# A change to a kernel

A Trainium2 kernel in Tile. Each change is traced through the code before it is run; then its result is given, and at the end why.

## The inputs

From the reference program:

~~~python
D_MODEL = 1024
BATCH = 1
SEQ = 1024
DEPTH = 2
DEC_BATCH = 8
DEC_SEQ = 8
PAST_LEN = 8192
PAGE_SIZE = 128
N_MIXERS = 2
N_A_LAYERS = (DEPTH + 1) // 2
N_B_LAYERS = DEPTH // 2
D_RNN = D_MODEL
RG_BLOCKS = 16
RG_BW = D_RNN // RG_BLOCKS
CONV_W = 4
RG_C = 8.0
GLA_HEADS = 4
GLA_DK = D_MODEL // 2
GLA_DV = D_MODEL
GLA_HK = GLA_DK // GLA_HEADS
GLA_HV = GLA_DV // GLA_HEADS
GLA_RANK = 16
GLA_TAU = 16.0
GLA_CHUNK = 64
GLA_IN = 2 * GLA_DK + 2 * GLA_DV + GLA_RANK
N_MEM = 256
XA_HEADS = 4
XA_HD = D_MODEL // XA_HEADS
D_FF = 4 * D_MODEL
EPS = 1e-6
kernel_name = "hybrid_rglru_gla_memxattn_step"
~~~

The reference program's inputs, by name, type and shape:

~~~text
x_prompt: float32 [1, 1024, 1024]
x_sample: float32 [8, 8, 1024]
mem_prompt: float32 [1, 256, 1024]
state_rglru_h: float32 [1, 8, 1024]
state_rglru_conv: float32 [1, 8, 3, 1024]
state_gla_S: float32 [1, 8, 4, 128, 256]
cache_mem_k: float32 [2, 8, 256, 4, 256]
cache_mem_v: float32 [2, 8, 256, 4, 256]
norm_mix_g: float32 [2, 1024]
norm_xa_g: float32 [2, 1024]
norm_mem_g: float32 [2, 1024]
norm_mlp_g: float32 [2, 1024]
final_norm_g: float32 [1024]
rg_w_in: float32 [1, 1024, 2048]
rg_conv_w: float32 [1, 4, 1024]
rg_conv_b: float32 [1, 1024]
rg_w_a: float32 [1, 16, 64, 64]
rg_b_a: float32 [1, 1024]
rg_w_x: float32 [1, 16, 64, 64]
rg_b_x: float32 [1, 1024]
rg_lambda: float32 [1, 1024]
rg_w_out: float32 [1, 1024, 1024]
gla_w_in: float32 [1, 1024, 3088]
gla_w_a2: float32 [1, 16, 512]
gla_b_a: float32 [1, 512]
gla_norm_g: float32 [1, 256]
gla_w_out: float32 [1, 1024, 1024]
xa_wq: float32 [2, 1024, 1024]
xa_wk: float32 [2, 1024, 1024]
xa_wv: float32 [2, 1024, 1024]
xa_wo: float32 [2, 1024, 1024]
mlp_w1: float32 [2, 1024, 4096]
mlp_w2: float32 [2, 4096, 1024]
~~~

## The kernel

This version passes the check below. Parts that the changes do not touch are left out, as marked.

~~~python
import types
from contextlib import ExitStack
import concourse.bass as bass
import concourse.tile as tile
from concourse import mybir
from concourse.masks import make_identity
F32 = mybir.dt.float32
R32 = mybir.dt.float32r
U8 = mybir.dt.uint8
AF = mybir.ActivationFunctionType
OP = mybir.AluOpType
AX = mybir.AxisListType
# ... lines 13 to 23 stand in the diff
V_N = 51
UNITS = {"kv": 32, "rg": 24, "xa": 16, "ml": 64, "gl": 32}
def f32(ap):
    return ap.bitcast(F32)
def strided(ap, dims):
    return bass.AP(tensor=ap.tensor, offset=ap.offset, ap=[list(ap.ap[0])] + [list(d) for d in dims])
class Step:
    def __init__(self, tc, a, ctx):
# ... lines 32 to 36 left out
        self.hp = pool("hidden")
# ... lines 38 to 51 left out
    def pa(self):
        return self.ps("pa", 2)
    def pb(self):
        return self.ps("pb", 3)
    def pm(self):
        return self.ps("pm", 3)
    def small(self, tag, cols, bufs=4):
        return self.sp.tile([128, cols], F32, name=tag, tag=tag, bufs=bufs)
    def new_phase(self, name, more_raw=0):
        self.more_raw = more_raw
        self.phase_end += UNITS[name[:2]]
        if self.phase_stack is not None:
            self.phase_stack.close()
        self.phase_stack = ExitStack()
        self.ph = self.phase_stack.enter_context(self.tc.tile_pool(name=name, bufs=1))
    def t(self, tag, shape, dtype=F32, bufs=1):
        return self.ph.tile(shape, dtype, name=tag, tag=tag, bufs=bufs)
    def mm3(self, out, lh, ll, rh, rl, first, last):
        mm = self.nc.tensor.matmul
        mm(out, lh, rh, start=first, stop=False)
        mm(out, lh, rl, start=False, stop=False)
        mm(out, ll, rh, start=False, stop=last)
# ... lines 74 to 156 left out
    def get(self):
        out = []
        self.pump()
        for _ in range(2):
            n = self.n_get
            assert n in self.ready, (n, self.n_split, self.n_load)
            hi, lo = self.ready.pop(n)
            out.append((n, hi, lo))
            self.n_get += 1
        return out
# ... lines 167 to 170 left out
    def tick(self):
        due, rest = [], []
        for n, fn in self.defq:
            (due if n <= 1 else rest).append((n - 1, fn))
        self.defq = rest
        for _, fn in due:
            fn()
    def after(self, n, fn):
        self.defq.append((n, fn))
    def pop(self):
        if self.pend:
            self.pend.pop(0)()
            self.tick()
# ... lines 184 to 191 left out
    def gemm_in(self, us, c, banks=None):
# ... lines 193 to 204 left out
    def gemm_tok(self, us, c, t0, tw, out):
        for half, (_, hi, lo) in enumerate(us):
            hv, lv = (t.rearrange("p (k m) -> p k m", k=4) for t in (hi, lo))
            for kk in range(4):
                k = half * 4 + kk
                xs = slice(t0, t0 + tw)
                mm = self.nc.tensor.matmul
# ... lines 212 to 214 left out
    def gemm_out(self, us, hT, c, norm=None, last=False):
        nc, w = self.nc, WID[c]
        hh, hl = hT
        per = 512 // w
# ... lines 219 to 230 left out
        if last:
            self.free(us)
        if norm is not None:
            self.norm_end(c, norm)
    def queue_out(self, us, hT, c, norm):
        self.pend.append(lambda: self.gemm_out(us, hT, c, norm, c == NC - 1))
    def hidden(self):
        hh = self.hp.tile([128, 2, MAXW], R32, name="hh", tag="hh", bufs=2)
        hl = self.hp.tile([128, 2, MAXW], R32, name="hl", tag="hl", bufs=2)
        return hh, hl
    def norm_tile(self, c, m, norm):
        nc, w = self.nc, WID[c]
        x = self.x[c][:, m, :]
        if m == 0:
            self.acc[c] = self.sp.tile([128, MAXW], F32, name="acc", tag="acc", bufs=2)
            nc.scalar.activation(self.acc[c][:, :w], x, AF.Square)
        else:
            sq = self.sp.tile([128, MAXW], F32, name="sq", tag="sq", bufs=2)
# ... lines 249 to 253 left out
        else:
            nc.scalar.activation(self.xh[c][:, m, :], x, AF.Copy, scale=g)
            nc.vector.scalar_tensor_tensor(self.xl[c][:, m, :], x, g, f32(self.xh[c][:, m, :]),
                                           op0=OP.mult, op1=OP.subtract)
# ... lines 258 to 260 left out
    def inv_rms(self, out, ms, rows, cols):
        nc = self.nc
        t = self.small("irms", 4)
        r, cs = out[:rows], slice(0, cols)
        nc.scalar.activation(t[:rows, cs], ms, AF.Ln, bias=self.eps[:rows, :])
        nc.scalar.activation(r, t[:rows, cs], AF.Exp, scale=-0.5)
        u = self.small("irms2", 4)
        nc.vector.scalar_tensor_tensor(u[:rows, cs], ms, EPS, r, op0=OP.add, op1=OP.mult)
        nc.vector.tensor_mul(u[:rows, cs], u[:rows, cs], r)
        nc.vector.tensor_scalar(u[:rows, cs], u[:rows, cs], -0.5, 1.5, op0=OP.mult, op1=OP.add)
        nc.vector.tensor_mul(r, r, u[:rows, cs])
    def rstd_sum(self, c, norm):
        nc = self.nc
# ... lines 274 to 283 stand in the diff
        p = self.pm()
        for j, t0, tw in TILES[c]:
            nc.tensor.transpose(p[:, t0:t0 + tw], self.rtok[:tw, j:j + 1].to_broadcast([tw, 128]), self.ident[:tw, :tw])
        nc.scalar.copy(self.rstd[c], p[:, :w])
# ... lines 288 to 290 left out
    def finish(self, c):
        nc, w = self.nc, WID[c]
        for m in range(NK):
            x = self.x[c][:, m, :]
            (nc.vector if m % 4 else nc.gpsimd).tensor_mul(x, x, self.rstd[c])
            if m % 4 == 3:
                nc.sync.dma_start(self.a.yT[:, m - 3:m + 1, COL[c]:COL[c] + w], self.x[c][:, m - 3:m + 1, :])
# ... lines 298 to 302 left out
    def consts(self):
        nc, a, cp = self.nc, self.a, self.cp
        self.ident = cp.tile([128, 128], F32, name="ident")
        make_identity(nc, self.ident)
# ... lines 307 to 310 left out
        self.rtok = cp.tile([128, 9], F32, name="rtok")
# ... lines 312 to 314 left out
        self.x = [self.xp.tile([128, NK, WID[c]], F32, name=f"x{c}") for c in range(NC)]
        self.xh = [self.xp.tile([128, NK, WID[c]], R32, name=f"xh{c}") for c in range(NC)]
        self.xl = [self.xp.tile([128, NK, WID[c]], R32, name=f"xl{c}") for c in range(NC)]
        self.rstd = [self.xp.tile([128, WID[c]], F32, name=f"rstd{c}") for c in range(NC)]
        self.acc = [None] * NC
    def mem_kv(self):
        nc, a = self.nc, self.a
        self.new_phase("kv", 2)
# ... lines 323 to 326 left out
        hi = [self.t("mh", [128, NK, 256], R32), self.xh[NC - 1]]
        lo = [self.t("ml", [128, NK, 256], R32), self.xl[NC - 1]]
        def parts(l, k):
# ... lines 330 to 352 left out
        tiles = [(c, m) for c in range(NC) for m in range(NK)]
# ... lines 354 to 364 left out
        for l in range(2):
            for is_v in range(2):
                for h in range(4):
                    us = self.get()
# ... lines 369 to 372 left out
                    for half, (_, wh, wl) in enumerate(us):
                        hv, lv = (t.rearrange("p (k m) -> p k m", k=4) for t in (wh, wl))
                        for m in range(2):
                            sl = slice(m * 128, m * 128 + 128)
                            for kk in range(4):
# ... lines 378 to 380 left out
                                if is_v:
                                    mm = nc.tensor.matmul
# ... lines 383 to 398 left out
                    if l == 0:
                        parts(1, n - 1)
                    fill(2)
                    self.tick()
        fill(NK, NC)
    def load_x(self, c):
        nc, a = self.nc, self.a
        for m in range(0, NK, 4):
            nc.sync.dma_start(self.x[c][:, m:m + 4, :], a.xT[:, m:m + 4, COL[c]:COL[c] + WID[c]])
    def rg_consts(self):
# ... lines 409 to 412 left out
        self.hl_prev = t("hlprev")
        nc.scalar.activation(e, lam, AF.Abs)
        nc.scalar.activation(e, e, AF.Exp, scale=-1.0)
        nc.vector.tensor_scalar(s, e, 2.0, None, op0=OP.add)
        nc.vector.reciprocal(s, s)
        nc.vector.tensor_mul(s, s, e)
        nc.vector.tensor_mul(s2, s, s)
        nc.vector.tensor_scalar(p, s2, 1.0 / 17.0, None, op0=OP.mult)
        for n in (15.0, 13.0, 11.0, 9.0, 7.0, 5.0, 3.0):
            nc.vector.scalar_tensor_tensor(p, p, 1.0 / n, s2, op0=OP.add, op1=OP.mult)
        nc.vector.scalar_tensor_tensor(p, p, 1.0, s, op0=OP.add, op1=OP.mult)
        nc.vector.tensor_scalar(s, lam, -1.0, 0.0, op0=OP.mult, op1=OP.max)
        nc.vector.scalar_tensor_tensor(p, p, 2.0, s, op0=OP.mult, op1=OP.add)
        nc.vector.tensor_scalar(self.m8, p, -8.0, None, op0=OP.mult)
        nc.vector.tensor_scalar(self.p8, p, 8.0, None, op0=OP.mult)
        nc.vector.tensor_scalar(self.m16, p, -16.0, None, op0=OP.mult)
    def rg_gate_w(self, g):
        nc, a = self.nc, self.a
        hi = self.t("gwh", [128, 2, 2, 128], R32)
        lo = self.t("gwl", [128, 2, 2, 128], R32)
        for f in range(2):
            raw = self.sp.tile([128, MAXW], F32, name="gw", tag="sq", bufs=2)
            w = raw[:, :256].rearrange("p (q j) -> p q j", q=2)
            nc.gpsimd.memset(raw[:, :256], 0.0)
            for q, src in enumerate((a.rg_w_a[0], a.rg_w_x[0])):
                for s in range(2):
                    nc.sync.dma_start(w[s * 64:s * 64 + 64, q, s * 64:s * 64 + 64], src[4 * g + 2 * f + s])
            nc.scalar.copy(hi[:, f], w)
            nc.vector.tensor_sub(lo[:, f], w, f32(hi[:, f]))
# ... lines 442 to 448 stand in the diff
        def Y(us, us_o, g, c):
            p = self.gemm_in(us, c)
# ... lines 451 to 457 stand in the diff
            if (g, c) == (3, NC - 1):
                self.table(gelu)
            nc.vector.tensor_mul(z, z, xc.pop(c)[:, :, :w])
            hT = self.hidden()
            nc.scalar.copy(hT[0][:, :, :w], z)
            nc.vector.tensor_sub(hT[1][:, :, :w], z, f32(hT[0][:, :, :w]))
            self.queue_out(us_o, hT, c, next_norm if g == 3 else None)
        def X(us, g, c):
            self.need(c, V_MIX)
            p = self.gemm_in(us, c)
# ... lines 468 to 488 stand in the diff
                    parts.append((lambda j, sv=sv: sv[:, :, j:j + 8], xc[c][:, f, 256:320].rearrange("p (b t) -> p b t", b=8)))
                    nc.gpsimd.tensor_copy(self.stage[:, ff, 0:24].rearrange("p (b j) -> p b j", b=8), sv[:, :, 8:11])
                    nc.gpsimd.tensor_copy(self.stage[:, ff, 24:27], s[:, 256:259])
                todo.append((ff, parts))
            for ff, parts in todo:
                for src, dst in parts:
                    nc.vector.tensor_scalar(dst, src(0), self.vec[:, ff, V_CW:V_CW + 1], self.vec[:, ff, V_CB:V_CB + 1],
                                            op0=OP.mult, op1=OP.add)
                    for j in range(1, 4):
                        nc.vector.scalar_tensor_tensor(dst, src(j), self.vec[:, ff, V_CW + j:V_CW + j + 1], dst,
                                                       op0=OP.mult, op1=OP.add)
            ch = self.t("xch", [128, 2, MAXW], R32, 1)
            cl = self.t("xcl", [128, 2, MAXW], R32, 1)
            nc.scalar.copy(ch[:, :, :w], xc[c][:, :, :w])
            nc.vector.tensor_sub(cl[:, :, :w], xc[c][:, :, :w], f32(ch[:, :, :w]))
            xcs[c] = (ch, cl)
        def G(gw, g, c):
            w = WID[c]
            gh, gl = gw
            ch, cl = xcs.pop(c)
            h = xc[c][:, :, :w]
            r, i, e = (self.t(n, [128, 2, MAXW])[:, :, :w] for n in ("rt", "it", "et"))
            for f in range(2):
                for d, q, v in ((r, 0, V_BA), (i, 1, V_BX)):
                    p = self.pm()
                    self.mm3(p[:, :w], gh[:, f, q, :], gl[:, f, q, :], ch[:, f, :w], cl[:, f, :w], True, True)
                    nc.scalar.activation(d[:, f], p[:, :w], AF.Sigmoid, bias=self.vec[:, 2 * g + f, v:v + 1])
            nc.vector.tensor_mul(i, i, h)
            for f in range(2):
                sc = slice(2 * g + f, 2 * g + f + 1)
# ... lines 519 to 525 stand in the diff
            nc.vector.tensor_mul(i, i, r)
            if c == NC - 1:
                tmp = self.small("h0t", 16, 2).rearrange("p (f b) -> p f b", f=2)
                first = lambda t: t[:, :, 256:320].rearrange("p f (b t) -> p f b t", b=8)[:, :, :, 0]
                nc.vector.tensor_mul(tmp, first(e), self.vec[:, 2 * g:2 * g + 2, V_H0:V_H0 + 8])
                nc.vector.tensor_add(first(i), first(i), tmp)
                nc.vector.memset(first(e), 0.0)
            for f in range(2):
                ff = 2 * g + f
# ... lines 535 to 541 stand in the diff
                nc.gpsimd.tensor_copy(st[:, :, 27:35], h[:, :, 256:320].rearrange("p f (b t) -> p f b t", b=8)[:, :, :, 7])
        for g in range(4):
            us_x = self.get()
            us_o = []
            X(us_x, g, 0)
            gw = self.rg_gate_w(g)
            self.tick()
# ... lines 549 to 574 stand in the diff
        nc = self.nc
        norm = V_MLP + l
        self.new_phase(f"mlp{l}", 1)
        self.wide_out = True
        for g in range(16):
# ... lines 580 to 583 left out
            for c in range(NC):
                w = WID[c]
                self.need(c, norm)
                if ua is None:
                    ua = self.get()
# ... lines 589 to 592 left out
                hh, hl = self.hidden()
                r = self.t("r", [128, 2, MAXW], F32, 2)[:, :, :w]
                for f in range(2):
                    nc.vector.scalar_tensor_tensor(r[:, f], p[f][:, :w], 0.0, self.rstd[c], op0=OP.max, op1=OP.mult)
                nc.scalar.activation(r, r, AF.Square)
                nc.scalar.copy(hh[:, :, :w], r)
                nc.vector.tensor_sub(hl[:, :, :w], r, f32(hh[:, :, :w]))
                self.tick()
                self.pop()
                if c == 0:
                    ub = self.get()
                self.queue_out(ub, (hh, hl), c, next_norm if g == 15 else None)
# ... lines 605 to 611 stand in the diff
        def split(ch, cl, src):
# ... lines 613 to 619 stand in the diff
            raw = load(src)
            hi = self.t(tag + "h", [128, 2, 256], R32)
            lo = self.t(tag + "l", [128, 2, 256], R32)
            split(hi, lo, raw)
            return hi, lo
        def Q(h, c):
            if c == 0:
                st["uq"] = self.get()
            p = self.gemm_in(st["uq"], c)
# ... lines 629 to 683 stand in the diff
            for dt in range(2):
# ... lines 685 to 692 stand in the diff
        def vals4(h, o):
            return [load(a.cache_v[l, o * 4 + i, h]) for i in range(4)]
        def dot4(out, o, lhs, rhs):
# ... lines 696 to 699 left out
        def turn(src):
            p = self.pm()
            for s in range(2):
                for o in range(2):
                    nc.tensor.transpose(p[:, s * 256 + o * 128:s * 256 + o * 128 + 128], src[:, o, s * 128:s * 128 + 128],
                                        self.ident)
            return p.rearrange("p (s o c) -> p s o c", s=2, o=2)
        def sample_s(h, o, k4):
            if o == 0:
# ... lines 709 to 715 stand in the diff
            p = turn(P)
            pt = self.t("pt", [128, 2, 2, 128])
            nc.scalar.copy(pt, p)
# ... lines 719 to 726 stand in the diff
                split(view(hT[0]), view(hT[1]), p[:, s].rearrange("p o (i c) -> p o i c", i=4)[:, :, :, 0:8])
        items = [(h, c) for h in range(4) for c in range(NC)]
        st["k"] = load_split(a.mem_kT[l, 0], "k")
        self.need(0, norm)
        Q(0, 0)
        self.tick()
        self.pop()
        scores(0, 0)
        for n, (h, c) in enumerate(items):
# ... lines 736 to 742 left out
            if nxt:
                self.need(nxt[1], norm)
                Q(*nxt)
                self.tick()
            p_trans(h, c)
            if tail:
# ... lines 749 to 751 left out
                P = sample_p(h)
            else:
                self.pop()
            hT = p_v(h, c)
# ... lines 756 to 759 left out
            if tail:
                sample_v(h, P, hT)
                self.pop()
            if uo is None:
                uo = self.get()
            self.queue_out(uo, hT, c, next_norm if h == 3 else None)
    def gla(self, next_norm):
        nc, a = self.nc, self.a
        norm = V_MIX + 1
        self.new_phase("gla")
# ... lines 770 to 777 stand in the diff
        nc.gpsimd.affine_select(tri, ones, pattern=[[1, 128]], compare_op=OP.is_ge, fill=0.0, base=0, channel_multiplier=-1)
        nc.gpsimd.memset(tri[0:64, 64:128], 0.0)
        pmask = self.t("pmask", [128, 128], U8)
        nc.gpsimd.tensor_copy(pmask, tri)
# ... lines 782 to 795 stand in the diff
        awr = self.t("tt", [128, MAXW], F32, 2)[:, :128].rearrange("p (k m) -> p k m", k=NK)
        nc.sync.dma_start(awr, w_in[:, 3072:3088].rearrange("(k p) m -> p k m", p=128))
        awp = self.t("gs", [128, 256], R32, 3).rearrange("p (k m) -> p k m", k=NK)
        nc.scalar.copy(awp[:, :, 0:16], awr)
        nc.vector.tensor_sub(awp[:, :, 16:32], awr, f32(awp[:, :, 0:16]))
        vo = [self.t(f"vo{j}", [128, 256]) for j in range(9)]
        aT, Z, S, s0s = {}, {}, {}, {}
        ss = self.t("oss", [128, 9])
        ro = self.t("oro", [128, 9])
        ntok = self.t("ntok", [128, 9])
        def a_lo(c):
            w = WID[c]
            p = self.pm()
# ... lines 809 to 813 left out
            aT[c] = self.sp.tile([128, MAXW], F32, name="aT", tag=tag, bufs=2)[:32, :w]
            nc.vector.tensor_mul(aT[c], p[:32, :w], self.rstd[c][:32, :])
        def z_chain(h, c):
            w = WID[c]
            if c == 0:
                Z["w"] = wa2 = self.t("wa2", [32, 128], F32, 1)
                for i in range(2):
                    nc.sync.dma_start(wa2[i * 16:i * 16 + 16, :], a.gla_w_a2[0, :, h * 128:h * 128 + 128])
            wa2 = Z["w"]
            p = self.pm()
# ... lines 824 to 841 stand in the diff
                nc.scalar.activation(eg[:, g0:g0 + n], bv[:, :, L - 1], AF.Exp, scale=1.0 / 16.0)
            nc.scalar.activation(e[0][:, :w], bc, AF.Exp, scale=1.0 / 16.0)
            nc.scalar.activation(e[1][:, :w], bc, AF.Exp, scale=-1.0 / 16.0)
            nc.scalar.activation(e[2][:, :w], d[:, :w], AF.Exp, scale=1.0 / 16.0)
            Z[c] = (*e, eg)
        def V(us, h, c):
            for j, t0, tw in TILES[c]:
                p = self.pa()
                self.gemm_tok(us, c, t0, tw, p[:tw, :256])
                self.need_rstd(c, norm)
                nc.scalar.activation(vo[j][:tw, :], p[:tw, :256], AF.Copy, scale=self.rtok[:tw, j:j + 1])
            if c == NC - 1:
                self.free(us)
        def QK(us, h, c):
            w = WID[c]
            p = self.gemm_in(us, c, self.pb)
            if c == NC - 1:
                self.free(us)
            qi, ki, ke, _ = Z[c]
            t = self.t("tt", [128, MAXW], F32, 2)[:, :w]
            nc.vector.scalar_tensor_tensor(t, p[0][:, :w], 128.0 ** -0.5, self.rstd[c], op0=OP.mult, op1=OP.mult)
            nc.vector.tensor_mul(qi[:, :w], qi[:, :w], t)
            t = self.t("tt", [128, MAXW], F32, 2)[:, :w]
            nc.vector.tensor_mul(t, p[1][:, :w], self.rstd[c])
            nc.vector.tensor_mul(ki[:, :w], ki[:, :w], t)
            nc.vector.tensor_mul(ke[:, :w], ke[:, :w], t)
        def core_a(h, c):
            qi, ki, ke, _ = Z[c]
            pk, p = self.pm(), self.pm()
            kT = self.t("kT", [128, 3, 128], F32, 1)
            for i, (j, t0, tw) in enumerate(TILES[c]):
                nc.tensor.transpose(pk[:tw, i * 128:i * 128 + 128], ke[:, t0:t0 + tw], self.ident)
            for i, (j, t0, tw) in enumerate(TILES[c]):
# ... lines 875 to 881 stand in the diff
            return kT
        def o_done(j, tw, p):
# ... lines 884 to 900 stand in the diff
                    n = 2 * i + s
# ... lines 902 to 915 stand in the diff
                    s0 = s0s.pop(b)
                    km = self.t("km", [64, 2, 128], F32, 2)
                    nc.vector.tensor_mul(km, kT[:64, 2:3, :].to_broadcast([64, 2, 128]),
                                         blk[:, b:b + 2, None].to_broadcast([64, 2, 128]))
                    p = self.pm()
                    for i in range(2):
                        g = (b + i) // 4 * 32
                        nc.tensor.matmul(po[g:g + 32, :256], qm[:, b + i, :], s0[:, i, :], start=False, stop=(b + i) % 4 == 3)
                        nc.tensor.matmul(p[:, i * 256:i * 256 + 256], km[:, i, :], vo[8][:64, :], start=True, stop=True)
                    for i in range(2):
                        nc.vector.scalar_tensor_tensor(s0[:, i, :], s0[:, i, :], eg[:, 4 + b + i:5 + b + i],
                                                       p[:, i * 256:i * 256 + 256], op0=OP.mult, op1=OP.add)
                    nc.gpsimd.dma_start(a.S_sample[0, b:b + 2, h].rearrange("b k v -> k b v"), s0)
                o_done(8, 64, po)
        def G(us, h, c):
            out = []
            for j, t0, tw in TILES[c]:
                p = self.pa()
                self.gemm_tok(us, c, t0, tw, p[:tw, :256])
                gs = self.t("gs", [128, 256], F32, 3)
                nc.scalar.activation(gs[:tw], p[:tw, :256], AF.Exp, scale=ntok[:tw, j:j + 1])
                nc.scalar.activation(gs[:tw], gs[:tw], AF.Ln, bias=1.0)
                nc.scalar.activation(gs[:tw], gs[:tw], AF.Exp, scale=-1.0)
                nc.vector.scalar_tensor_tensor(gs[:tw], p[:tw, :256], self.rtok[:tw, j:j + 1], gs[:tw], op0=OP.mult, op1=OP.mult)
                out.append(gs)
            if c == NC - 1:
                self.free(us)
# ... lines 943 to 950 stand in the diff
            for gs, (j, t0, tw) in zip(gss, TILES[c]):
                nc.vector.scalar_tensor_tensor(vo[j][:tw], vo[j][:tw], ro[:tw, j:j + 1], gs[:tw], op0=OP.mult, op1=OP.mult)
        def T(us_o, h, c):
            w = WID[c]
            hT = self.hidden()
            for dt in range(2):
                p = self.pm()
                for j, t0, tw in TILES[c]:
                    nc.tensor.transpose(p[:, t0:t0 + tw], vo[j][:tw, dt * 128:dt * 128 + 128], self.ident[:tw, :tw])
                gn = self.vec[:, dt, V_GN:V_GN + 1]
                nc.scalar.activation(hT[0][:, dt, :w], p[:, :w], AF.Copy, scale=gn)
                nc.vector.scalar_tensor_tensor(hT[1][:, dt, :w], p[:, :w], gn, f32(hT[0][:, dt, :w]),
                                               op0=OP.mult, op1=OP.subtract)
            self.queue_out(us_o, hT, c, next_norm if h == 3 else None)
        for h in range(4):
            us = self.get()
            for c in range(NC):
                self.need(c, norm)
                V(us, h, c)
                self.tick()
                self.pop()
            if h == 0:
                for c in range(NC):
                    a_lo(c)
                nc.vector.tensor_scalar(ntok[:, 0:8], self.rtok[:, 0:8], -1.0, None, op0=OP.mult)
                nc.vector.tensor_scalar(ntok[:64, 8:9], self.rtok[:64, 8:9], -1.0, None, op0=OP.mult)
            S["cur"] = self.t("S", [128, 256], F32, 2)
            nc.gpsimd.memset(S["cur"], 0.0)
            z_chain(h, 0)
# ... lines 980 to 994 stand in the diff
                    uo.extend(self.get())
                    self.pop()
                gss = G(ug, h, c)
# ... lines 998 to 1007 stand in the diff
                    T(uo, h, c - 1)
            self.pop()
            T(uo, h, NC - 1)
    def run(self):
# ... lines 1012 to 1015 left out
        self.rg(V_XA)
# ... lines 1017 to 1021 left out
        while self.pend:
            self.pop()
        while self.defq:
            self.tick()
# ... lines 1026 to 1064 left out
    for name, shape in _OUTS:
# ... lines 1066 to 1076 left out
~~~

## The check

Each version is built for the chip and then run in the instruction-level simulator with its race detector on. The run must end, and the outputs must be finite and agree with the reference within bounds. A version can fail by a data race, a semaphore race, a deadlock, NaN or inf, wrong values, a read of memory that it has not written, or a refusal by the build. The simulator fills memory that was never written with NaN and refuses most reads of bytes that still belong to an earlier tile. Tile gives a tile its slot at its first write; tiles of one tag take their slots in the order in which the code first writes them, while other ready work may be reordered; a deadlock over slots is found when the kernel is built. The race detector takes semaphore waits and drains, with what follows from them, as order. Queue order serves between TensorE's matmuls and transposes, except in the row-tile case below; on another engine it does not order a compute instruction's write after an earlier compute instruction's read, whatever the distance. It also counts as data races, when nothing orders them, two engines on one PSUM bank and 32-partition quadrant, reads included; two matmuls from different row tiles of one tiling mode into one bank and quadrant; and two Pool instructions in which different Q7 cores both read or both write the same 16 partitions, the cores being counted from each operand's start partition. A wait on an engine's compute instruction covers its earlier compute instructions. Most reads of SBUF or PSUM bytes last written under another tensor's name are refused, padding included.

## Change 1, to the kernel above

~~~diff
--- before.py
+++ after.py
@@ -13,11 +13,13 @@
 D = 1024
 NK = D // 128
 EPS = 1e-6
-COL = [0, 256, 512, 768]
-WID = [256, 256, 256, 320]
+COL = [0, 384, 768]
+WID = [384, 384, 320]
+PRO = [384, 384, 256]
 NC = len(COL)
-TILES = [[(0, 0, 128), (1, 128, 128)], [(2, 0, 128), (3, 128, 128)], [(4, 0, 128), (5, 128, 128)],
+TILES = [[(0, 0, 128), (1, 128, 128), (2, 256, 128)], [(3, 0, 128), (4, 128, 128), (5, 256, 128)],
          [(6, 0, 128), (7, 128, 128), (8, 256, 64)]]
+PTILES = [[t for t in ts if t[2] == 128] for ts in TILES]
 MAXW = max(WID)
 V_MIX, V_XA, V_MEM, V_MLP, V_FIN = 0, 2, 4, 6, 8
 V_CW, V_CB, V_BA, V_BX, V_LAM, V_H0, V_CS, V_GB, V_GN = 9, 13, 14, 15, 16, 17, 25, 49, 50
@@ -274,10 +276,10 @@
         p = self.pm()
         for i, (j, t0, tw) in enumerate(TILES[c]):
             nc.tensor.matmul(p[:tw, i:i + 1], self.acc[c][:, t0:t0 + tw], self.ones, start=True, stop=True)
-        j0 = TILES[c][0][0]
-        self.inv_rms(self.rtok[:, j0:j0 + 2], p[:, 0:2], 128, 2)
+        j0, n = TILES[c][0][0], len(PTILES[c])
+        self.inv_rms(self.rtok[:, j0:j0 + n], p[:, 0:n], 128, n)
         if c == NC - 1:
-            self.inv_rms(self.rtok[:, 8:9], p[:64, 2:3], 64, 1)
+            self.inv_rms(self.rtok[:, 8:9], p[:64, n:n + 1], 64, 1)
         self.after(1, lambda: self.rstd_row(c, norm))
     def rstd_row(self, c, norm):
         nc, w = self.nc, WID[c]
@@ -442,7 +444,7 @@
         return hi, lo
     def rg(self, next_norm):
         nc, a = self.nc, self.a
-        self.new_phase("rg", 1)
+        self.new_phase("rg")
         halo = self.t("halo", [128, 2, 3])
         self.stage = self.t("stage", [128, NK, 36])
         xc, xcs = {}, {}
@@ -451,7 +453,7 @@
             if c == NC - 1:
                 self.free(us)
             w = WID[c]
-            z = self.t("gy", [128, 2, MAXW], F32, 2)[:, :, :w]
+            z = self.t("gy", [128, 2, MAXW])[:, :, :w]
             for f in range(2):
                 nc.vector.tensor_mul(z[:, f], p[f][:, :w], self.rstd[c])
             gelu = nc.scalar.activation(z, z, AF.Gelu_apprx_tanh)
@@ -468,21 +470,21 @@
             self.need_rstd(c, V_MIX)
             if c == NC - 1:
                 self.free(us)
-            w = WID[c]
-            xc[c] = self.t("xc", [128, 2, MAXW], F32, 3)
+            w, pw = WID[c], PRO[c]
+            xc[c] = self.t("xc", [128, 2, MAXW], F32, 2)
             todo = []
             for f in range(2):
                 ff = 2 * g + f
-                s = self.t("xs", [128, 3 + 256 + 88], F32, 2)
+                s = self.t("xs", [128, 3 + MAXW], F32, 2)
                 if c == 0:
                     nc.vector.memset(s[:, 0:3], 0.0)
                 else:
                     nc.gpsimd.tensor_copy(s[:, 0:3], halo[:, f, :])
-                nc.vector.tensor_mul(s[:, 3:259], p[f][:, :256], self.rstd[c][:, :256])
-                nc.gpsimd.tensor_copy(halo[:, f, :], s[:, 256:259])
-                parts = [(lambda j, s=s: s[:, j:j + 256], xc[c][:, f, :256])]
+                nc.vector.tensor_mul(s[:, 3:3 + pw], p[f][:, :pw], self.rstd[c][:, :pw])
+                nc.gpsimd.tensor_copy(halo[:, f, :], s[:, pw:pw + 3])
+                parts = [(lambda j, s=s: s[:, j:j + pw], xc[c][:, f, :pw])]
                 if c == NC - 1:
-                    sv = s[:, 259:].rearrange("p (b t) -> p b t", b=8)
+                    sv = s[:, 259:347].rearrange("p (b t) -> p b t", b=8)
                     nc.gpsimd.tensor_copy(sv[:, :, 0:3], self.vec[:, ff, V_CS:V_CS + 24].rearrange("p (b j) -> p b j", b=8))
                     nc.vector.tensor_mul(sv[:, :, 3:11], p[f][:, 256:320].rearrange("p (b t) -> p b t", b=8),
                                          self.rstd[c][:, 256:320].rearrange("p (b t) -> p b t", b=8))
@@ -519,7 +521,7 @@
                 nc.scalar.activation(e[:, f], r[:, f], AF.Exp, scale=self.m8[:, sc])
                 nc.scalar.activation(r[:, f], r[:, f], AF.Tanh, scale=self.p8[:, sc])
             for f in range(2):
-                q = self.t("q", [128, MAXW])[:, :w]
+                q = self.t("xs", [128, 3 + MAXW], F32, 2)[:, :w]
                 nc.scalar.activation(q, e[:, f], AF.Square)
                 nc.vector.scalar_tensor_tensor(r[:, f], q, 1.0, r[:, f], op0=OP.add, op1=OP.mult)
             nc.scalar.activation(r, r, AF.Sqrt)
@@ -535,7 +537,7 @@
                 nc.vector.tensor_tensor_scan(h[:, f], e[:, f], i[:, f], 0.0 if c == 0 else self.hl_prev[:, ff:ff + 1],
                                              OP.mult, OP.add)
             if c < NC - 1:
-                nc.gpsimd.tensor_copy(self.hl_prev[:, 2 * g:2 * g + 2], h[:, :, 255])
+                nc.gpsimd.tensor_copy(self.hl_prev[:, 2 * g:2 * g + 2], h[:, :, PRO[c] - 1])
             else:
                 st = self.stage[:, 2 * g:2 * g + 2, :]
                 nc.gpsimd.tensor_copy(st[:, :, 35], h[:, :, 255])
@@ -549,26 +551,20 @@
             self.pop()
             X(us_x, g, 1)
             self.tick()
+            self.pop()
             G(gw, g, 0)
             self.pop()
+            us_y = self.get()
+            Y(us_y, us_o, g, 0)
+            self.tick()
             X(us_x, g, 2)
             self.tick()
             G(gw, g, 1)
-            us_y = self.get()
-            Y(us_y, us_o, g, 0)
-            self.tick()
-            X(us_x, g, 3)
-            self.tick()
-            G(gw, g, 2)
             Y(us_y, us_o, g, 1)
             self.tick()
             us_o.extend(self.get())
-            G(gw, g, 3)
-            self.pop()
+            G(gw, g, 2)
             Y(us_y, us_o, g, 2)
-            self.tick()
-            self.pop()
-            Y(us_y, us_o, g, 3)
             self.tick()
         nc.gpsimd.dma_start(a.rg_state, self.stage)
     def mlp(self, l, next_norm):
@@ -605,7 +601,7 @@
     def xattn(self, l, next_norm):
         nc, a = self.nc, self.a
         norm = V_XA + l
-        self.new_phase(f"xa{l}", 1)
+        self.new_phase(f"xa{l}")
         qs = self.t("qs", [128, 2, 8, 32])
         nc.gpsimd.memset(qs, 0.0)
         st = {}
@@ -613,7 +609,7 @@
             nc.scalar.copy(ch, src)
             nc.vector.tensor_sub(cl, src, f32(ch))
         def load(src):
-            t = self.t("kvt", [128, 2, 256], F32, 7)
+            t = self.t("kvt", [128, 2, 256], F32, 6)
             nc.sync.dma_start(t, src.rearrange("(t p) c -> p t c", p=128))
             return t
         def load_split(src, tag):
@@ -629,55 +625,59 @@
             if c == NC - 1:
                 self.free(st["uq"])
             self.need_rstd(c, norm)
-            q = self.t("q", [128, 2, 256])
+            pw = PRO[c]
+            q = self.t("q", [128, 2, MAXW])[:, :, :pw]
             for f in range(2):
-                nc.vector.scalar_tensor_tensor(q[:, f, :], p[f][:, :256], 1.0 / 16.0, self.rstd[c][:, :256],
+                nc.vector.scalar_tensor_tensor(q[:, f, :], p[f][:, :pw], 1.0 / 16.0, self.rstd[c][:, :pw],
                                                op0=OP.mult, op1=OP.mult)
                 if c == NC - 1:
                     v8 = lambda ap: ap.rearrange("p (b t) -> p b t", b=8)
                     nc.vector.scalar_tensor_tensor(qs[:, f, :, 0:8], v8(p[f][:, 256:320]), 1.0 / 16.0,
                                                    v8(self.rstd[c][:, 256:320]), op0=OP.mult, op1=OP.mult)
-            qh = self.t("qh", [128, 2, 256], R32)
-            ql = self.t("ql", [128, 2, 256], R32)
+            qh = self.t("qh", [128, 2, MAXW], R32)[:, :, :pw]
+            ql = self.t("ql", [128, 2, MAXW], R32)[:, :, :pw]
             split(qh, ql, q)
             st["q"] = (qh, ql)
         def softmax(p, out):
             mx = self.small("mx", 2)
             sm = self.small("smx", 2)
-            pv = p.rearrange("p (t m) -> p t m", t=2)
-            nc.vector.tensor_reduce(mx, pv, AX.X, OP.max, negate=True)
-            for t in range(2):
+            n = out.shape[1]
+            pv = p[:, :n * 256].rearrange("p (t m) -> p t m", t=n)
+            nc.vector.tensor_reduce(mx[:, :n], pv, AX.X, OP.max, negate=True)
+            for t in range(n):
                 nc.scalar.activation(out[:, t, :], pv[:, t, :], AF.Exp, bias=mx[:, t:t + 1], accum_out=sm[:, t:t + 1])
-            nc.vector.reciprocal(sm, sm)
-            for t in range(2):
+            nc.vector.reciprocal(sm[:, :n], sm[:, :n])
+            for t in range(n):
                 nc.vector.tensor_scalar(out[:, t, :], out[:, t, :], sm[:, t:t + 1], None, op0=OP.mult)
         def scores(h, c):
             qh, ql = st["q"]
             kh, kl = st["k"]
-            p = self.pm()
-            for t in range(2):
-                o = p[:, t * 256:t * 256 + 256]
-                ts = slice(t * 128, t * 128 + 128)
-                for dt in range(2):
-                    mm = nc.tensor.matmul
-                    mm(o, qh[:, dt, ts], kh[:, dt, :], start=dt == 0, stop=False)
-                    mm(o, qh[:, dt, ts], kl[:, dt, :], start=False, stop=False)
-                    mm(o, ql[:, dt, ts], kh[:, dt, :], start=False, stop=dt == 1)
-            P = self.t("P", [128, 2, 256])
-            softmax(p, P)
+            n = PRO[c] // 128
+            P = self.t("P", [128, 3, 256])
+            for b in range(0, n, 2):
+                p = self.pm()
+                for t in range(b, min(b + 2, n)):
+                    o = p[:, (t - b) * 256:(t - b) * 256 + 256]
+                    ts = slice(t * 128, t * 128 + 128)
+                    for dt in range(2):
+                        mm = nc.tensor.matmul
+                        mm(o, qh[:, dt, ts], kh[:, dt, :], start=dt == 0, stop=False)
+                        mm(o, qh[:, dt, ts], kl[:, dt, :], start=False, stop=False)
+                        mm(o, ql[:, dt, ts], kh[:, dt, :], start=False, stop=dt == 1)
+                softmax(p, P[:, b:min(b + 2, n), :])
             st["P", c] = P
         def p_trans(h, c):
             P = st.pop(("P", c))
-            p = self.pm()
+            pw = PRO[c]
+            hh, hl = self.hidden()
             for mt in range(2):
-                for t in range(2):
-                    nc.tensor.transpose(p[:, mt * 256 + t * 128:mt * 256 + t * 128 + 128],
-                                        P[:, t, mt * 128:mt * 128 + 128], self.ident)
-            hh, hl = self.hidden()
-            pv = p.rearrange("p (a b) -> p a b", a=2)
-            split(hh[:, :, :256], hl[:, :, :256], pv)
+                p = self.pm()
+                for t in range(pw // 128):
+                    nc.tensor.transpose(p[:, t * 128:t * 128 + 128], P[:, t, mt * 128:mt * 128 + 128], self.ident)
+                split(hh[:, mt, :pw], hl[:, mt, :pw], p[:, :pw])
             st["PT"] = (hh, hl)
         def p_v(h, c):
+            pw = PRO[c]
             ph_, pl = st.pop("PT")
             vh, vl = st["v"]
             hT = self.hidden()
@@ -685,8 +685,8 @@
                 p = self.pm()
                 ds = slice(dt * 128, dt * 128 + 128)
                 for mt in range(2):
-                    self.mm3(p[:, :256], vh[:, mt, ds], vl[:, mt, ds], ph_[:, mt, :256], pl[:, mt, :256], mt == 0, mt == 1)
-                split(hT[0][:, dt, :256], hT[1][:, dt, :256], p[:, :256])
+                    self.mm3(p[:, :pw], vh[:, mt, ds], vl[:, mt, ds], ph_[:, mt, :pw], pl[:, mt, :pw], mt == 0, mt == 1)
+                split(hT[0][:, dt, :pw], hT[1][:, dt, :pw], p[:, :pw])
             return hT
         def keys4(h, o):
             return [load(a.cache_kT[l, o * 4 + i, h]) for i in range(4)]
@@ -709,7 +709,7 @@
                 st["s"] = self.pb()
             dot4(st["s"], o, lambda s, i: qs[:, s, o * 4 + i, :], k4)
         def sample_p(h):
-            P = self.t("P", [128, 2, 256])
+            P = self.t("P", [128, 3, 256])[:, 0:2, :]
             softmax(st.pop("s"), P)
             return P
         def sample_v(h, P, hT):
@@ -719,8 +719,8 @@
             so = self.pb()
             for o in range(2):
                 dot4(so, o, lambda s, i: pt[:, s, o, i * 32:i * 32 + 32], vals4(h, o))
-            ot = self.t("q", [128, 2, 256])
-            nc.vector.tensor_copy(ot.rearrange("p a b -> p (a b)"), so)
+            ot = self.t("q", [128, 2, MAXW])[:, :, 0:256]
+            nc.vector.tensor_copy(ot, so.rearrange("p (a b) -> p a b", a=2))
             p = turn(ot)
             for s in range(2):
                 view = lambda t: t[:, s, 256:320].rearrange("p (o i t) -> p o i t", o=2, i=4)
@@ -770,8 +770,10 @@
         w_in = a.gla_w_in[0]
         smask = self.t("smask", [128, MAXW])
         nc.gpsimd.memset(smask, 1.0)
-        nc.gpsimd.memset(smask[:, 0:256].rearrange("p (n t) -> p n t", t=64)[:, :, 0], 0.0)
-        nc.gpsimd.memset(smask[:, 256:320].rearrange("p (n t) -> p n t", t=8)[:, :, 0], 0.0)
+        nc.gpsimd.memset(smask.rearrange("p (n t) -> p n t", t=64)[:, :, 0], 0.0)
+        smask8 = self.t("smask8", [128, 64])
+        nc.gpsimd.memset(smask8, 1.0)
+        nc.gpsimd.memset(smask8.rearrange("p (n t) -> p n t", t=8)[:, :, 0], 0.0)
         ones = self.t("tt", [128, MAXW], F32, 2)[:, :128]
         nc.gpsimd.memset(ones, 1.0)
         tri = self.t("tt", [128, MAXW], F32, 2)[:, :128]
@@ -782,14 +784,14 @@
         blk = self.t("blk", [64, 8])
         nc.gpsimd.affine_select(blk, ones[:64, :8], pattern=[[-8, 8]], compare_op=OP.is_ge, fill=0.0, base=0, channel_multiplier=1)
         nc.gpsimd.affine_select(blk, blk, pattern=[[8, 8]], compare_op=OP.is_ge, fill=0.0, base=7, channel_multiplier=-1)
-        tri8 = self.t("tm", [128, MAXW])[:64, :64]
+        tri8 = self.t("ki", [128, MAXW])[:64, :64]
         nc.gpsimd.tensor_mul(tri8.rearrange("p (b t) -> p b t", b=8), tri[:64, :64].rearrange("p (b t) -> p b t", b=8),
                              blk[:, :, None].to_broadcast([64, 8, 8]))
         smk = self.t("smk", [64, 64], U8)
         nc.gpsimd.tensor_copy(smk, tri8)
-        atts = [self.t(f"att{i}", [128, 128]) for i in range(2)]
-        atts.append(self.t("att8", [64, 64]))
-        for t in atts:
+        atts = [self.t(f"att{i}", [128, 128]) for i in range(3)]
+        att8 = self.t("att8", [64, 64])
+        for t in atts + [att8]:
             nc.gpsimd.memset(t, 0.0)
         qm = self.t("qm", [128, 8, 32])
         nc.gpsimd.memset(qm, 0.0)
@@ -824,18 +826,21 @@
             nc.tensor.matmul(p[:, :w], wa2, aT[c], start=True, stop=True)
             gb = self.vec[:, h, V_GB:V_GB + 1]
             t = self.t("tt", [128, MAXW], F32, 2)[:, :w]
-            m = self.t("tm", [128, MAXW], F32, 1)[:, :w]
+            e = [self.t("qi", [128, MAXW], F32, 2), self.t("ki", [128, MAXW]), self.t("ke", [128, MAXW])]
+            m = e[1][:, :w]
             bc = self.t("tt", [128, MAXW], F32, 2)[:, :w]
             nc.scalar.activation(t, p[:, :w], AF.Abs, bias=gb)
             nc.scalar.activation(t, t, AF.Exp, scale=-1.0)
             nc.scalar.activation(t, t, AF.Ln, bias=1.0)
             nc.vector.tensor_scalar(m, p[:, :w], gb, 0.0, op0=OP.add, op1=OP.min)
             nc.vector.tensor_sub(m, m, t)
-            nc.vector.tensor_tensor_scan(bc, smask[:, :w], m, 0.0, OP.mult, OP.add)
-            e = [self.t(n, [128, MAXW], F32, 2) for n in ("qi", "ki", "ke")]
+            pw = PRO[c]
+            nc.vector.tensor_tensor_scan(bc[:, :pw], smask[:, :pw], m[:, :pw], 0.0, OP.mult, OP.add)
+            if c == NC - 1:
+                nc.vector.tensor_tensor_scan(bc[:, pw:], smask8, m[:, pw:], 0.0, OP.mult, OP.add)
             eg = self.t("eg", [128, 12], F32, 2)
             d = self.t("tt", [128, MAXW], F32, 2)
-            for t0, n, L, g0 in ((0, 4, 64, 0),) + (((256, 8, 8, 4),) if c == NC - 1 else ()):
+            for t0, n, L, g0 in ((0, PRO[c] // 64, 64, 0),) + (((256, 8, 8, 4),) if c == NC - 1 else ()):
                 bv = bc[:, t0:t0 + n * L].rearrange("p (n t) -> p n t", t=L)
                 nc.vector.tensor_sub(d[:, t0:t0 + n * L].rearrange("p (n t) -> p n t", t=L),
                                      bv[:, :, L - 1:L].to_broadcast([128, n, L]), bv)
@@ -875,7 +880,7 @@
                 nc.tensor.matmul(p[:tw, i * 128:i * 128 + tw], ki[:, t0:t0 + tw], qi[:, t0:t0 + tw], start=True, stop=True)
             for i, (j, t0, tw) in enumerate(TILES[c]):
                 nc.scalar.copy(kT[:tw, i, :], pk[:tw, i * 128:i * 128 + 128])
-                nc.vector.copy_predicated(atts[i], smk if j == 8 else pmask, p[:tw, i * 128:i * 128 + tw])
+                nc.vector.copy_predicated(att8 if j == 8 else atts[i], smk if j == 8 else pmask, p[:tw, i * 128:i * 128 + tw])
             if c == NC - 1:
                 nc.gpsimd.tensor_copy(strided(qm[:, 0, 0:1], [[128, 2], [40, 4], [1, 8]]),
                                       qi[:, 256:320].rearrange("p (g b t) -> p g b t", g=2, b=4))
@@ -884,17 +889,22 @@
             nc.vector.tensor_copy(vo[j][:tw, :], p[:tw, :256])
             nc.scalar.activation(p[:tw, :256], p[:tw, :256], AF.Square, accum_out=ss[:tw, j:j + 1])
         def load_s0(h, b):
-            s0 = self.t("s0", [128, 2, 256], F32, 3)
+            s0 = self.t("s0", [128, 2, 256], F32, 2)
             nc.sync.dma_start(s0, a.state_gla_S[0, b:b + 2, h].rearrange("b k v -> k b v"))
             s0s[b] = s0
         def core_b(h, c, kT):
             qi, ki, ke, eg = Z.pop(c)
-            kvs = [self.pm(), self.pm()]
-            for i, (j, t0, tw) in enumerate(TILES[c][:2]):
+            kvs = {}
+            def kv(i):
+                j = PTILES[c][i][0]
+                kvs[i] = self.pm()
                 for s in range(2):
-                    nc.tensor.matmul(kvs[s][:, i * 256:i * 256 + 256], kT[s * 64:s * 64 + 64, i, :],
+                    nc.tensor.matmul(kvs[i][:, s * 256:s * 256 + 256], kT[s * 64:s * 64 + 64, i, :],
                                      vo[j][s * 64:s * 64 + 64, :], start=True, stop=True)
-            for i, (j, t0, tw) in enumerate(TILES[c][:2]):
+            kv(0)
+            for i, (j, t0, tw) in enumerate(PTILES[c]):
+                if i + 1 < len(PTILES[c]):
+                    kv(i + 1)
                 p = self.pm()
                 nc.tensor.matmul(p[:, :256], atts[i], vo[j], start=True, stop=False)
                 for s in range(2):
@@ -902,14 +912,14 @@
                     nc.tensor.matmul(p[s * 64:s * 64 + 64, :256], qi[:, t0 + s * 64:t0 + s * 64 + 64], S["cur"],
                                      start=False, stop=True)
                     new = self.t("S", [128, 256], F32, 2)
-                    nc.vector.scalar_tensor_tensor(new, S["cur"], eg[:, n:n + 1], kvs[s][:, i * 256:i * 256 + 256],
+                    nc.vector.scalar_tensor_tensor(new, S["cur"], eg[:, n:n + 1], kvs[i][:, s * 256:s * 256 + 256],
                                                    op0=OP.mult, op1=OP.add)
                     S["cur"] = new
                 o_done(j, tw, p)
             if c == NC - 1:
                 nc.gpsimd.dma_start(a.S_prompt[0, 0, h], S.pop("cur"))
                 po = self.pa()
-                nc.tensor.matmul(po[:64, :256], atts[2], vo[8][:64, :], start=True, stop=False)
+                nc.tensor.matmul(po[:64, :256], att8, vo[8][:64, :], start=True, stop=False)
                 for b in range(0, 8, 2):
                     if b not in s0s:
                         load_s0(h, b)
@@ -943,8 +953,9 @@
             return out
         def gate(gss, c):
             j0 = TILES[c][0][0]
-            nc.vector.tensor_scalar(ss[:, j0:j0 + 2], ss[:, j0:j0 + 2], 1.0 / 256.0, None, op0=OP.mult)
-            self.inv_rms(ro[:, j0:j0 + 2], ss[:, j0:j0 + 2], 128, 2)
+            n = len(PTILES[c])
+            nc.vector.tensor_scalar(ss[:, j0:j0 + n], ss[:, j0:j0 + n], 1.0 / 256.0, None, op0=OP.mult)
+            self.inv_rms(ro[:, j0:j0 + n], ss[:, j0:j0 + n], 128, n)
             if c == NC - 1:
                 nc.vector.tensor_scalar(ss[:64, 8:9], ss[:64, 8:9], 1.0 / 256.0, None, op0=OP.mult)
                 self.inv_rms(ro[:64, 8:9], ss[:64, 8:9], 64, 1)
@@ -980,15 +991,16 @@
             us = self.get()
             QK(us, h, 0)
             self.tick()
-            z_chain(h, 1)
-            QK(us, h, 1)
-            self.tick()
             ug, uo = None, []
             for c in range(NC):
                 if c == NC - 1:
-                    for b in range(0, 6, 2):
+                    for b in range(0, 4, 2):
                         load_s0(h, b)
                 kT = core_a(h, c)
+                if c + 1 < NC:
+                    z_chain(h, c + 1)
+                    QK(us, h, c + 1)
+                    self.tick()
                 if ug is None:
                     ug = self.get()
                 if c == NC - 1:
@@ -998,10 +1010,6 @@
                 self.tick()
                 core_b(h, c, kT)
                 gate(gss, c)
-                if c + 2 < NC:
-                    z_chain(h, c + 2)
-                    QK(us, h, c + 2)
-                    self.tick()
                 if c == NC - 1:
                     self.pop()
                 if c:
~~~

### Trace

1. The hunks, in order.
- Constants: three chunks of width 384, 384, 320; new `PRO`, `PTILES`; `MAXW` becomes 384.
- `rstd_sum`: `inv_rms` over `n` columns of a `pm` bank.
- `rg`: `more_raw` dropped; `gy` to 1 buffer, `xc` to 2; `xs` is 387 wide; `q` moves onto tag `xs`; `hl_prev` column; new call order.
- `xattn`: `more_raw` dropped; `kvt` 7 to 6; `q`, `qh`, `ql` 384 wide; `P` has 3 rows; `scores` uses up to two `pm` tiles; `p_trans` one `pm` tile per `mt`; `p_v` width `pw`; `ot` is a slice.
- `gla` constants: `smask`, new `smask8`, `tri8` on tag `ki`, three `atts` plus `att8`.
- `z_chain`: `ki`, `ke` to 1 buffer, `m` aliases `e[1]`, split scan, `eg` range.
- `core_a`: `att8`. `load_s0`: 2 buffers.
- `core_b`: `kvs` indexed by token tile `i`, with the half `s` as a column offset.
- `gate`: `n` columns. Main loop: `z_chain`/`QK` one chunk ahead, two `s0` preloads.

2. Constants and `rstd_sum`. 384 + 384 + 256 = 1024 prompt columns, and 64 sample columns stay at 256:320 of the last chunk. 384 fp32 is 1536 bytes, inside a 2 KiB bank. For c=0, `j0=0`, `n=3`; c=1, `j0=3`; c=2, `j0=6`, `n=2`, and `p[:64, 2:3]` is tile i=2, as written by the matmul loop. `irms` has 4 columns, enough for 3. In `gemm_out`, `per = 512 // w` is 1 for 384, as for 320; its body is left out.

3. `rg`, `xc` with 2 slots. Does `X(us_x, g, 2)` find a slot? The order is X0, X1, G0, Y0, X2, G1, Y1, G2, Y2. Y0 does the last read of `xc[0]` (`xc.pop(c)`) and needs G0 and `us_y`, neither of which depends on X2. X2 therefore takes slot 0 after Y0, and the next group's X0 takes slot 1 after Y1. `xch`/`xcl` have one slot: X1 writes them after G0's `mm3` reads X0's pair, and G0's matmuls need nothing from X1. `q` on `xs` takes slots freed by the convolution reads of X1's `s` tiles, which come before the `xch` copy, so no cycle forms.

4. `rg` indices. For c<2, `s[:, 3:387]` is written and `src(3)` reads 3:387; the halo is 384:387, the last three values. For c=2, `sv` is 259:347, 88 = 8 × 11 columns, all written by the two `sv` instructions. `h[:, :, 383]` is the last prompt column of chunks 0 and 1. Whether `self.get()` finds its weight units with `more_raw` at 0 is decided in lines left out.

5. `xattn`. `scores` with n=3: b=0 gives t=0,1 into columns 0:256 and 256:512 of one bank; the group for t=0 ends before t=1 starts, so the second `start=True` clears no open group. b=2 gives t=2 in a fresh tile, `softmax` with n=1 reading `p[:, :256]`, `mx[:, :1]`, `sm[:, :1]`, all written. For c=2, row 2 of `P` stays unwritten and `p_trans` reads only `range(256 // 128)`. `p_trans` fills `p[:, :pw]` by `pw // 128` transposes, then `split` reads it on ScalarE and VectorE; `f32(ch)` orders the second after the first. `kvt` with 6 slots: `keys4` makes four tiles live, and later loads take slots as matmuls finish; the call order is partly left out. `turn(ot)` reads `src[:, o, 0:256]`, the part the copy writes.

6. `gla` constants and `z_chain`. 384 = 6 × 64, so `smask` rearranges. `tri8` on `ki` is last read by the copy into `smk`, before any `z_chain`. `tt` order of first writes is `t`, `bc`, `d` over 2 slots; `d` needs `t` released, which happens at `tensor_sub(m, m, t)`. `m` is `e[1]`: its last reads are the scans, and the `Exp` into `e[1]` reads `bc`, the scans' output, so it follows them. For c<2, `eg[:, 0:6]` is written and `n = 2 * i + s` runs 0..5; for c=2, 0:4 and 4:12. With one slot, `ki` of chunk c+1 is written after `core_a(h, c)`, its last reader; `core_b` unpacks `ki`, `ke` but reads only `qi` and `eg`, which keep 2 slots.

7. `core_a`, `gate`, `s0`. i=2 on chunks 0 and 1 uses `atts[2]`, now 128 × 128 and zeroed by the memset loop; j=8 uses `att8`. `ss[:, j0:j0+n]` is written by `o_done` for each tile in `PTILES[c]`. `s0`: b=0 and b=2 are preloaded; b=4 takes slot 0 after the `S_sample` store of b=0, which needs nothing from b=4.

8. `core_b`, `pm` slots (3). First writes: kv0, kv1, p(0), kv2, p(1), p(2). kv2 needs kv0, released after the i=0 state updates, which need only `S` and kv0. p(1) needs a slot held by kv1, p(0) or kv2; p(0) is freed by `o_done`. No deadlock arises here.

9. `core_b`, the two matmuls of `kv(i)`. Do they share a bank from different row tiles? Trip i=0:
- s=0: operands `kT[0:64, 0, :]` and `vo[j][0:64, :]`, contraction 64, start partition 0; output `kvs[0][:, 0:256]`, bytes 0..1023, 128 partitions.
- s=1: operands `kT[64:128, 0, :]` and `vo[j][64:128, :]`, start partition 64; output `kvs[0][:, 256:512]`, bytes 1024..2047, 128 partitions.
The Trainium skill, "TensorE: Matmul & The Clock Gate", states that the row position follows the operands' start partition and that matmuls in distinct row groups run concurrently. So these are row tiles 0 and 64 of one 64-row mode. Both outputs lie in the one tile `kvs[i] = self.pm()`, one bank, all four quadrants. The Trainium skill, "PSUM — Partial Sum Buffer", states that different row tiles may not write one bank together, and that disjoint columns do not avoid a collision.

10. Is the pair ordered? The two are adjacent on TensorE, in `for s in range(2)`. Both inputs of s=1 are tiles already read by s=0, written before it, so no instruction of s=1's inputs depends on s=0, and the output columns are disjoint. Tile gives two TensorE instructions queue order only, which the check does not accept across row tiles. The old indexing `kvs[s]` gave each row tile its own tile; that separation is removed. The race appears at h=0, c=0, `kv(0)`, and again at every `kv(i)`.

11. Space. Tiles grow from 320 to 384 columns, while `xc`, `gy`, `kvt`, `s0`, `ki`, `ke` lose slots and `tm`, `q` of `rg` go. The weight pool sizes are left out, so no total can be formed.

12. Weighing. The printed lines close every slot and index question in steps 2 to 8; a refusal for space or a weight-unit deadlock would come first but rests on unseen lines. The one fault shown is the row-tile pair of steps 9 and 10, present on every schedule. The forecast is a PSUM bank race reported at the first `kv(0)` in `gla`.

Verdict before the run: it fails with a data race (chance of passing: 5 in 100).

### Result

The version failed with a data race.

~~~text
PsumBankConflict: PSUM bank conflict (core 0): PE WRITE(pm_14732) and the earlier PE WRITE(pm_14732) both use PSUM bank 4, partitions 0-31, and nothing orders them: the earlier instruction is PE instruction #9477 and engine PE is only synchronized with PE instructions through #9428. PSUM collision: two Tensor Engine matmuls from different row tiles (stationary operands at SBUF partitions 0 and 64, tiling mode 64x128) write the same PSUM bank quadrant (partitions 0-127 and 0-127) without ordering. The PE array runs different row tiles of one tiling mode concurrently; on trn2 this is NRT error 1004 (PSUM_COLLISION) at 4 or more fp32 columns per matmul and silently wrong sums at 1-2 columns.
Prior Instruction I-14733 :  PE Matmult out=[dt.float32@pm_14732_set:[[512, 128], [1, 256]]] in=[dt.float32@vo0_13994_set:[[256, 64], [1, 256]], dt.float32@kT_14552_set:[[384, 64], [1, 128]]] start_tensor_calc=True stop_tensor_calc=True tile_size=(64, 128) tile_position=(0, 0) 
Current Instruction I-14734 :  PE Matmult out=[dt.float32@pm_14732_set+256:[[512, 128], [1, 256]]] in=[dt.float32@vo0_13994_set+16384:[[256, 64], [1, 256]], dt.float32@kT_14552_set+24576:[[384, 64], [1, 128]]] start_tensor_calc=True stop_tensor_calc=True tile_size=(64, 128) tile_position=(64, 0)  update:S[PE_49]+=2
~~~

## Trying a fix

Steps 9 and 10 found it: I-14733 at tile_position (0, 0) and I-14734 at (64, 0) are the `s` pair of `kv(0)`, both in `pm_14732`, bank 4. The repair gives each `s` its own `pm` tile, with token tiles in pairs.

~~~diff
--- before.py
+++ after.py
@@ -895,15 +895,12 @@
         def core_b(h, c, kT):
             qi, ki, ke, eg = Z.pop(c)
-            kvs = {}
-            def kv(i):
-                j = PTILES[c][i][0]
-                kvs[i] = self.pm()
-                for s in range(2):
-                    nc.tensor.matmul(kvs[i][:, s * 256:s * 256 + 256], kT[s * 64:s * 64 + 64, i, :],
-                                     vo[j][s * 64:s * 64 + 64, :], start=True, stop=True)
-            kv(0)
             for i, (j, t0, tw) in enumerate(PTILES[c]):
-                if i + 1 < len(PTILES[c]):
-                    kv(i + 1)
+                o = i % 2 * 256
+                if i % 2 == 0:
+                    kvs = [self.pm(), self.pm()]
+                    for k, (jk, _, _) in enumerate(PTILES[c][i:i + 2]):
+                        for s in range(2):
+                            nc.tensor.matmul(kvs[s][:, k * 256:k * 256 + 256], kT[s * 64:s * 64 + 64, i + k, :],
+                                             vo[jk][s * 64:s * 64 + 64, :], start=True, stop=True)
                 p = self.pm()
                 nc.tensor.matmul(p[:, :256], atts[i], vo[j], start=True, stop=False)
@@ -913,5 +910,5 @@
                                      start=False, stop=True)
                     new = self.t("S", [128, 256], F32, 2)
-                    nc.vector.scalar_tensor_tensor(new, S["cur"], eg[:, n:n + 1], kvs[i][:, s * 256:s * 256 + 256],
+                    nc.vector.scalar_tensor_tensor(new, S["cur"], eg[:, n:n + 1], kvs[s][:, o:o + 256],
                                                    op0=OP.mult, op1=OP.add)
                     S["cur"] = new
~~~

Each live `pm` tile of `kvs` now receives one row tile only. First writes run kvs pair, p(0), p(1), kvs pair, p(2) over three slots; the second pair needs only earlier `o_done` and state updates, so no cycle forms. No SBUF is added. The build of the failing version already fitted. The remaining risk is a later fault in `gla` or `xattn(1)` that this race hid; the printed indices show none. Chance of passing: 88 in 100.

The patched version passed the check.

The passing run confirms that the race is gone and that the new order of slots builds; the patched version was not run on a chip. The patch cures the fault: each `kvs` tile takes one row tile. It gives up the look-ahead at i=2, whose `kvs` matmuls `kv(i + 1)` placed before p(1) and which now stand after `o_done` of i=1. The wider chunks stay.

## Why change 1 failed

The deciding rule, in the message and in the Trainium skill, "PSUM — Partial Sum Buffer", is that different row tiles of one tiling mode may not write one bank and quadrant unordered, disjoint columns included. Before the change `kvs[s]` kept one tile per row tile. A chip would be harmed: skill and message agree on error 1004 at 4 or more fp32 columns, and these matmuls write 256 (not run on a chip).

The trace in hindsight. The forecast was right, by the true cause. Steps 9 and 10 decided it, and both hold. The message names `vo0` and a `kT` offset of column 0, which fits `kv(0)` of chunk 0. Step 8 is too narrow where it says that the i=0 state updates "need only `S` and kv0": both also read `eg`, and the second `new` takes the slot of the `S` that the p(0) matmul of s=0 reads, since tag `S` has 2 slots. p(0) is first written before kv2, so the conclusion of step 8 stands. Step 12 overstates that the printed lines "close every slot and index question in steps 2 to 8", since steps 2, 4 and 5 leave some of them to unseen lines.

Steps 2, 4, 5 and 11 rested on left-out lines (`gemm_out`, the weight units, the `kvt` call order, pool sizes). The build succeeded, which settles space and slot deadlock for the failing version, and the run got through to `gla`. The patched version's pass shows no second fault in the simulator among the lines it shares.

To carry over. When a change re-indexes the PSUM outputs of matmuls whose operands start at different partitions (0 and 64 here), check that different row tiles of one tiling mode still write different PSUM tiles or different quadrants, or that a wait or an explicit drain orders them; different columns of one bank do not separate them.
